# A change to a kernel

A Trainium2 kernel in Tile for eight cores. Each change is traced through the code before it is run; then its result is given, and at the end why.

## The inputs

From the reference program:

~~~python
D_MODEL = 1024
BATCH = 1
SEQ = 512
DEPTH = 1
NORM_EPS = 1e-6
D_FF = 2816
ATTN_HEAD_DIM = 64
ATTN_HEADS_PER_GROUP = 4
ATTN_GROUPS = ((128, 1), (512, 4), (2048, 16))
N_ATTN_GROUPS = 3
ATTN_WIDTH = N_ATTN_GROUPS * ATTN_HEADS_PER_GROUP * ATTN_HEAD_DIM
ATTN_OUT_WIDTH = ATTN_HEADS_PER_GROUP * ATTN_HEAD_DIM
ROPE_THETA = 500000.0
ROPE_DIM = ATTN_HEAD_DIM // 4
RWKV_HEAD_DIM = 64
RWKV_WIDTH = D_MODEL
RWKV_HEADS = RWKV_WIDTH // RWKV_HEAD_DIM
DECAY_LORA = 64
ICLR_LORA = 64
GATE_LORA = 160
RWKV_GN_EPS = 64e-5
RWKV_STREAM = 3 * RWKV_WIDTH + DECAY_LORA + ICLR_LORA + GATE_LORA
IN_COLS = 3 * ATTN_WIDTH + RWKV_STREAM + 2 * D_MODEL
kernel_name = 'hybrid_dilated_attn_rwkv7_macaron'
_drawn_inputs = setup_float32
def setup_float32(seed: int = 0) -> dict:
    key = jax.random.key(0)
    ks = iter(jax.random.split(key, 40))
    f32 = jnp.float32
    def nrm(shape, scale):
        return jax.random.normal(next(ks), shape, f32) * scale
    def gain(shape):
        return 1.0 + 0.05 * jax.random.normal(next(ks), shape, f32)
    L, D, F = DEPTH, D_MODEL, D_FF
    RW, H, N = RWKV_WIDTH, RWKV_HEADS, RWKV_HEAD_DIM
    return {
        'x': nrm((BATCH, SEQ, D), 1.0),
        'ffn1_norm': gain((L, D)),
        'ffn1_w_gate': nrm((L, D, F), D ** -0.5),
        'ffn1_w_up': nrm((L, D, F), D ** -0.5),
        'ffn1_w_down': nrm((L, F, D), F ** -0.5),
        'mix_norm': gain((L, D)),
        'w_in': nrm((L, D, IN_COLS), D ** -0.5),
        'gate_bias': nrm((L, 2 * D), 0.1),
        'attn_w_up': nrm((L, ATTN_OUT_WIDTH, D), ATTN_OUT_WIDTH ** -0.5),
        'rwkv_mu': jax.random.uniform(next(ks), (L, RWKV_STREAM), f32),
        'rwkv_w0': jax.random.uniform(next(ks), (L, RW), f32, -6.0, -1.0),
        'rwkv_w2': nrm((L, DECAY_LORA, RW), 0.1 * DECAY_LORA ** -0.5),
        'rwkv_a0': nrm((L, RW), 0.1),
        'rwkv_a2': nrm((L, ICLR_LORA, RW), 0.1 * ICLR_LORA ** -0.5),
        'rwkv_g2': nrm((L, GATE_LORA, RW), GATE_LORA ** -0.5),
        'rwkv_k_k': 0.85 + 0.05 * jax.random.normal(next(ks), (L, RW), f32),
        'rwkv_k_a': gain((L, RW)),
        'rwkv_r_k': nrm((L, H, N), 0.1),
        'rwkv_ln_w': gain((L, RW)),
        'rwkv_ln_b': nrm((L, RW), 0.02),
        'rwkv_w_out': nrm((L, RW, D), RW ** -0.5),
        'w_o': nrm((L, D, D), D ** -0.5),
        'ffn2_norm': gain((L, D)),
        'ffn2_w_gate': nrm((L, D, F), D ** -0.5),
        'ffn2_w_up': nrm((L, D, F), D ** -0.5),
        'ffn2_w_down': nrm((L, F, D), F ** -0.5),
        'final_norm': gain((D,)),
    }
def setup_float32(seed=0):
    import zlib
    import numpy as np
    out = dict(_drawn_inputs(seed))
    spreads = {}
    factors = {'gate_bias': 4.987,
     'rwkv_w2': 8.0,
     'rwkv_a0': 4.375,
     'rwkv_a2': 4.751,
     'rwkv_k_k': 4.424,
     'rwkv_k_a': 3.643,
     'rwkv_ln_w': 4.351,
     'rwkv_ln_b': 8.0,
     'ffn2_norm': 2.961}
    for name, (base, spread) in spreads.items():
        noise = np.random.default_rng([zlib.crc32(name.encode()), seed]).standard_normal(out[name].shape)
        drawn = base * np.exp(spread * noise) if base else spread * noise
        out[name] = jnp.asarray(drawn.astype(out[name].dtype))
    for name, factor in factors.items():
        out[name] = (out[name] * factor).astype(out[name].dtype)
    return out
def setup_inputs():
    return {k: jnp.asarray(v).astype(jnp.bfloat16) for k, v in setup_float32(0).items()}
~~~

## The kernel

This version passes the check below. Parts that the changes do not touch are left out, as marked.

~~~python
import numpy as np
import concourse.bass as bass
from concourse import mybir
FP = mybir.dt.float32
BF = mybir.dt.bfloat16
AF = mybir.ActivationFunctionType
OP = mybir.AluOpType
ALL = ("core_a", "core_b", "hbm")
GROUPS = [list(range(8))]
DBG_NAMES = []
DBG = False
S, D, F = 512, 1024, 2816
FC = F // 8
EPS = 1e-6
GN_EPS = 64e-5
EXPM05 = float(np.exp(-0.5))
PIECES = ((0, 128), (128, 128), (256, 96))
C_R, C_K, C_V, C_L, C_G = 2304, 3328, 4352, 5376, 5664
def input_shard_spec():
    col3 = (None, None, ALL)
    row2 = (None, ALL)
    return {
        "ffn1_w_gate": col3, "ffn1_w_up": col3, "ffn1_w_down": col3,
        "ffn2_w_gate": col3, "ffn2_w_up": col3, "ffn2_w_down": col3,
        "attn_w_up": col3, "rwkv_w2": col3, "rwkv_a2": col3, "rwkv_g2": col3,
        "rwkv_w_out": col3, "w_o": col3,
        "rwkv_w0": row2, "rwkv_a0": row2, "rwkv_k_k": row2, "rwkv_k_a": row2,
        "rwkv_ln_w": row2, "rwkv_ln_b": row2, "mix_norm": row2, "ffn2_norm": row2,
        "rwkv_r_k": (None, ALL, None), "final_norm": (ALL,),
    }
def _bf16(a):
    import ml_dtypes
    return np.ascontiguousarray(a).astype(ml_dtypes.bfloat16)
def _constants():
# ... lines 35 to 51 left out
    P, J = pl[:, None], i64[None, :]
# ... lines 53 to 68 left out
    def rope(pos):
        ang = pos[None, :].astype(np.float64) * inv[:, None]
        c = np.ones((64, len(pos)))
        s = np.zeros((64, len(pos)))
        c[0:8] = c[8:16] = np.cos(ang)
        s[0:8] = s[8:16] = np.sin(ang)
        return np.concatenate([c, c], 0), np.concatenate([s, s], 0)
# ... lines 76 to 94 left out
def kernel(tc, ins, outs):
    nc = tc.nc
    V, A, T, G, SP = nc.vector, nc.scalar, nc.tensor, nc.gpsimd, nc.sync
# ... lines 98 to 101 left out
    HS = (slice(0, 64), slice(64, 128))
    PAT = "R p f -> S p R f"
    LNEXP = "natural_log_exp_and_others"
    def dbg(name, ap):
        if DBG:
            t = nc.dram_tensor("dbg_" + name, list(ap.shape), ap.dtype)
            DBG_NAMES.append("dbg_" + name)
            SP.dma_start(out=t[tuple(slice(None) for _ in ap.shape)], in_=ap)
    ET = mybir.EngineType
    def after(inst, *others, sync=False):
        cls = mybir.DependencyClass.Sync if sync else mybir.DependencyClass.NoSync
        for o in others:
            tc.add_manual_dep(inst.ins, o.ins.name, mybir.DependencyInfo(cls, mybir.DependencyReason.SCHED_ONLY), reason="order")
        return inst
    from contextlib import ExitStack
    with ExitStack() as es:
        sb = es.enter_context(tc.sbuf_pool(name="sb", bufs=1))
        wk = es.enter_context(tc.sbuf_pool(name="wk", bufs=2))
        ps = es.enter_context(tc.psum_pool(name="ps", bufs=1))
        pcur = [sb]
        def st(shape, dt, name, tag=None, pool=None):
            return (pool or pcur[0]).tile(shape, dt, name=name, tag=tag or name)
        def scope(name):
            return tc.sbuf_pool(name=name, bufs=1, reuse_waits="tile")
        def pj(shape=(128, 512), dt=FP):
            return ps.tile(list(shape), dt, name="pj", tag="pj", bufs=3)
        def pkk(shape=(128, 512), dt=FP):
            return ps.tile(list(shape), dt, name="pkk", tag="pkk", bufs=1)
        def ph(H, shape=(128, 512), dt=FP):
            return ps.tile(list(shape), dt, name=f"ph{H}", tag=f"ph{H}", bufs=2)
        pid = SP.partition_id()
        pidg = G.partition_id()
        half_sp = SP.snap(pid % 2)
        j_sp = SP.snap(pid // 2)
        half_g = G.snap(pidg % 2)
        p1 = scope("p1")
        p1p = p1.__enter__()
        xf = ins["x"].rearrange("b s d -> (b s) d")
        xn = st([128, 4, 1024], BF, "xn", pool=p1p)
        idb = st([128, 256], BF, "idb")
        A.dma_start(out=idb[:], in_=cid_d[:, :])
# ... lines 143 to 145 left out
        A.dma_start(out=grow[:], in_=ins["ffn1_norm"][0].rearrange("(a b) -> a b", a=8))
# ... lines 147 to 156 left out
        def vload(names, ap, n=128):
            i = len(vidx)
            for q, nm in enumerate(names):
                vidx[nm] = i + q
            G.dma_start(out=vrow[i:i + len(names), 0:n], in_=ap)
# ... lines 162 to 169 left out
        def load_down(name, src, pool, deps=None):
            w = st([128, 3, 8, 128], BF, name, pool=pool)
            v = src.rearrange("(r f) d -> f r d", r=8)
            for i, (o, n) in enumerate(PIECES):
                d = SP.dma_start(out=w[0:n, i, :, :], in_=v[o:o + n, :, :])
                if deps:
                    after(d, *deps, sync=True)
            return w
        wd1 = load_down("wd1", ins["ffn1_w_down"][0], p1p)
        cm = st([128, main_np.shape[1]], BF, "cm")
        def K(name):
            o, n = offs[name]
            return cm[:, o:o + n]
        win = ins["w_in"][0].rearrange("(k p) c -> p k c", p=128)
        w_lora = st([128, 8, 288], BF, "w_lora")
        SP.dma_start(out=w_lora[:], in_=win[:, :, C_L:C_L + 288])
        w_rkv = st([128, 3, 8, 128], BF, "w_rkv")
        SP.dma_start(out=w_rkv[:, 0], in_=win[:, :, bass.ds(pid * 128 + C_K, 128)])
        def mm(out, lhsT, rhs, start=True, stop=True):
            return T.matmul(out, lhsT=lhsT, rhs=rhs, start=start, stop=stop)
# ... lines 190 to 192 left out
        def rsqrt(out, in_, ei, scale=1.0):
            a = A.activation(out, in_, AF.Ln, scale=scale, bias=eps[0:in_.shape[0], ei:ei + 1])
            b = A.activation(out, out, AF.Exp, scale=-0.5)
            return a, b
        def coll(bufs, sems):
            return tc.collective(replica_groups=GROUPS, shared_outs=bufs, sems=sems)
        def send(cc, sem, out, in_, pat=PAT):
            inc = cc.remote_dma_broadcast_einops(out, in_, remote_sem=sem, repeat=pat)
            cc.wait_inc(sem, inc, acquire=[out])
        mpe = tc.manual_schedule(engines={ET.PE})
        mpe.__enter__()
# ... lines 204 to 213 left out
        for t in range(4):
            junk = wk.tile([128, 1024], BF, name="junk", tag="b2k", bufs=2)
# ... lines 216 to 228 left out
        def token_scales():
            for q in range(2):
                mm(pr1[:], onesf[:], dg[:, q].rearrange("p a b -> p (a b)"), q == 0, q == 1)
            V.tensor_copy(rsb1[:], pr1[:])
        def ffn_hidden(cc, sems, halls, h, wgu, rsb, tag, first, mid=None):
            hids = []
            for i, (o, n) in enumerate(PIECES):
                pg, pu = pj(), pj()
                PH = ((pg, o), (pu, FC + o))
                lo, hi = (0, 256), (256, 512)
                if i == 0:
                    seq = [(PH[0], lo), (PH[0], hi), (PH[1], lo), (PH[1], hi)] if first else [(PH[0], lo), (PH[1], lo), (PH[0], hi), (PH[1], hi)]
                elif i == 1:
                    seq = [(PH[0], (0, 512)), (PH[1], (0, 512))]
                else:
                    seq = [(PH[0], lo), (PH[1], lo), (PH[0], hi), (PH[1], hi)]
                for q, ((p_, wo), (c0, c1)) in enumerate(seq):
                    for k in range(8):
                        mm(p_[0:n, c0:c1], wgu[:, k, wo:wo + n], h[:, k, c0:c1], k == 0, k == 7)
                    if i == 0 and q in ((1,) if first else (1, 2)):
                        mid()
                sg = wk.tile([128, 512], BF, name="sg", tag="sg")
                hid = wk.tile([128, 512], BF, name="hid" + tag, tag=f"hid{i}", bufs=1)
                gs = wk.tile([128, 512], FP, name="gs", tag="f32", bufs=2)
                for c0, c1 in ((lo, hi) if i == 2 else ((0, 512),)):
                    cs_ = slice(c0, c1)
                    V.tensor_tensor(gs[0:n, cs_], pg[0:n, cs_], rsb[0:n, cs_], OP.mult)
                    silu = A.activation(sg[0:n, cs_], gs[0:n, cs_], AF.Silu)
                    V.tensor_tensor(sg[0:n, cs_], sg[0:n, cs_], rsb[0:n, cs_], OP.mult)
                    V_last = V.tensor_tensor(hid[0:n, cs_], pu[0:n, cs_], sg[0:n, cs_], OP.mult)
                    si = i + (1 if c0 and i == 2 else 0)
                    send(cc, sems[si], halls[i][0:n, :, cs_], hid[0:n, cs_])
                    ffn_hidden.last = V_last
            return silu
        ones16 = st([8, 128], BF, "ones16")
# ... lines 264 to 266 left out
        def send_ss(cc, sem, x, ssall, n=512):
            sq = wk.tile([128, 512], BF, name="sq", tag="sq")
            pq = ph(1, [1, 512])
            sso = wk.tile([1, 512], BF, name="sso", tag="sso", bufs=1)
            for c0 in range(0, n, 256):
                c = slice(c0, c0 + 256)
                A.activation(sq[:, c], x[:, c], AF.Square)
                mm(pq[0:1, c], ones_c[:], sq[:, c])
                last = A.copy(sso[:, c], pq[0:1, c])
            send(cc, sem, ssall, sso[:, 0:n], "R p f -> S (R p) f")
            return last
        def token_rs(ssall, out, n=512):
            pb = ph(0)
            mm(pb[:, 0:n], ones16[:], ssall[:, 0:n])
            t = wk.tile([128, 512], FP, name="lnrs", tag="f32", bufs=2)
            a = A.activation(t[:, 0:n], pb[:, 0:n], AF.Ln, bias=eps[:, 0:1])
            return pb, (a, A.activation(out, t[:, 0:n], AF.Exp, scale=-0.5))
# ... lines 284 to 287 left out
        halls = [st([128, 8, 512], BF, f"halla{i}", pool=p1p) for i in range(3)]
        vec = st([128, 32], FP, "vec")
        vd = st([128, 8], FP, "vd")
        def vc(name, n=128):
            i = vidx[name]
            return vec[0:n, i:i + 1]
# ... lines 294 to 334 left out
        def late(out, in_):
            after(SP.dma_start(out=out, in_=in_), ssi, sync=True)
# ... lines 337 to 341 left out
        def load_at(sls):
            for sl, (part, g) in sls:
                late(w_at[:, :, sl, :], win[:, :, bass.ds(j_sp * 64 + part * 768 + g * 256, 64)])
        slots = list(enumerate(((1, 0), (2, 0), (0, 1), (0, 2), (1, 1), (1, 2), (2, 1), (2, 2), (0, 0))))
# ... lines 346 to 380 left out
        rsbh = st([128, 512], BF, "rsbh")
        def proj(wfn, n=128, rhs=None, out=None, src=None):
            p = pj() if out is None else out
            for k in range(8):
                mm(p[0:n, :] if out is None else p, wfn(k), src[:, k, :] if rhs is None else rhs(k), k == 0, k == 7)
            return p
        def shift_post(ab, name):
            V.tensor_tensor(ab, ab, rsbh[:].unsqueeze(1).broadcast_to([128, 2, 512]), OP.mult)
            o = st([128, 512], BF, name)
            V.tensor_copy(o[:, 0:1], ab[:, 0, 0:1])
            V.tensor_tensor(o[:, 1:512], ab[:, 0, 1:512], ab[:, 1, 0:511], OP.add)
            return o
        def shift_norm(p, mu, omc, n, name):
            t1 = wk.tile([128, 512], BF, name="t1", tag="d", bufs=2)
            A.activation(t1[0:n, :], p[0:n, :], AF.Copy, scale=omc)
            o = st([128, 512], BF, name)
            V.tensor_copy(o[0:n, 0:1], t1[0:n, 0:1])
            V.scalar_tensor_tensor(o[0:n, 1:512], p[0:n, 0:511], mu, t1[0:n, 1:512], OP.mult, OP.add)
            return o
        c3 = lambda ap: ap.rearrange("p (m i) -> p m i", i=64)
# ... lines 401 to 403 left out
        e1 = st([128, 8, 65], BF, "e1")
        G.memset(e1[:, :, 0:1], 1.0)
        abs_ = [oall[:, 2 * i:2 * i + 2, :] for i in range(4)]
# ... lines 407 to 414 left out
        e2 = st([128, 512], BF, "e2")
        pc = st([128, 8], FP, "pc")
        at = st([128, 512], BF, "at")
        bt = st([128, 512], BF, "bt")
        kf = st([128, 512], BF, "kf")
        rt = st([128, 512], BF, "rt")
        kt = st([128, 512], BF, "kt")
        def raw(p, wfn, H):
            for k in range(8):
                r = mm(p[:, H * 256:(H + 1) * 256], wfn(k), xall[:, k, H * 256:(H + 1) * 256], k == 0, k == 7)
            return r
        def pre(i, part, p, H, col, eng):
            hs = slice(0, 512) if H is None else slice(H * 256, (H + 1) * 256)
            if eng is A:
                A.activation(abs_[i][:, part, hs], p[:, hs], AF.Copy, scale=col)
            else:
                V.tensor_scalar(abs_[i][:, part, hs], p[:, hs], col, None, OP.mult)
        WL, WK, WR, WV = (lambda k: w_lora[:, k, 0:128]), (lambda k: w_rkv[:, 0, k, :]), (lambda k: w_rkv[:, 1, k, :]), (lambda k: w_rkv[:, 2, k, :])
        ml, mk_, mr, mv = vc("mu_l0"), vc("mu_k"), vc("mu_r"), vc("mu_v")
        ol, ok_, or_, ov = om[:, 4:5], om[:, 5:6], om[:, 0:1], om[:, 1:2]
        def xnorm(e, k):
            e.tensor_tensor(xh[:, k, :], xall[:, k, :], rsbh[:], OP.mult)
        mae = tc.manual_schedule(engines={ET.Activation, ET.DVE, ET.Pool})
        mae.__enter__()
        HB = (slice(0, 256), slice(256, 512))
# ... lines 440 to 454 left out
        raw(p_k, WK, 1)
        pre(1, 0, p_k, 1, ok_, A)
        pre(1, 1, p_k, 1, mk_, V)
        A.activation(zl0[0:64, :], zl0[0:64, :], AF.Tanh)
        p_r = pj()
        raw(p_r, WR, 0)
        raw(p_r, WR, 1)
        kz = shift_post(abs_[1], "kz")
        pu_ = ph(0)
        mm(pu_[:], w2[0:64, :], zl0[0:64, :])
        thw = wk.tile([128, 512], FP, name="thw", tag="f32", bufs=2)
        A.activation(thw[:], pu_[:], AF.Tanh, scale=0.5, bias=vd[:, 0:1])
        pa_ = ph(1)
        mm(pa_[:], w2[64:128, :], zl0[64:128, :])
        A.activation(tha[:], pa_[:], AF.Tanh, scale=0.5, bias=vd[:, 1:2])
        A.preload_act_table_set(LNEXP)
        kk = wk.tile([128, 512], BF, name="kk", tag="kk", bufs=1)
        V.tensor_scalar(kk[:], kz[:], vc("rwkv_k_k"), None, OP.mult)
        ksq = wk.tile([128, 512], BF, name="ksq", tag="sq")
        V.tensor_tensor(ksq[:], kk[:], kk[:], OP.mult)
        p_v = pj()
        raw(p_v, WV, 0)
        pk = ph(0)
        mm(pk[:], blk, ksq[:])
        raw(p_v, WV, 1)
        lw = wk.tile([128, 512], FP, name="lw", tag="f32", bufs=2)
        V.tensor_scalar(lw[:], thw[:], 1.0, -0.5 * EXPM05, OP.add, OP.mult)
        rm = rmask[:].rearrange("p a b -> p (a b)")
        def scan(H):
            V.tensor_tensor_scan(cs[:, HB[H]], rm[:, HB[H]], lw[:, HB[H]], 0.0, OP.mult, OP.add)
        scan(0)
        inv = wk.tile([128, 512], FP, name="inv", tag="inv", bufs=1)
# ... lines 487 to 489 left out
        invh = wk.tile([128, 512], BF, name="invh", tag="d", bufs=2)
        A.activation(invh[:], inv[:], AF.Exp, scale=-0.5, bias=eps[:, 3:4])
        nak = wk.tile([128, 512], BF, name="nak", tag="d", bufs=2)
        V.tensor_scalar(nak[:], tha[:], -0.5, -0.5, OP.mult, OP.add)
        V.tensor_scalar(kf[:], tha[:], vd[:, 2:3], vd[:, 3:4], OP.mult, OP.add)
        xnorm(V, 0)
        V.tensor_tensor(kn[:], kk[:], invh[:], OP.mult)
        xnorm(V, 1)
        V.tensor_tensor(nak[:], nak[:], kn[:], OP.mult)
        for H in range(2):
            A.activation(e1[:, 4 * H:4 * H + 4, 1:65], c3(cs[:, HB[H]]), AF.Exp)
            A.activation(e2[:, HB[H]], cs[:, HB[H]], AF.Exp, scale=-1.0)
        A.activation(pc[:], c3(cs[:])[:, :, 63], AF.Exp)
        A.preload_act_table_set("exp_and_others")
        def decayed(H):
            V.tensor_tensor(c3(at[:, HB[H]]), c3(kn[:, HB[H]]), e1[:, 4 * H:4 * H + 4, 0:64], OP.mult)
            V.tensor_tensor(bt[:, HB[H]], nak[:, HB[H]], e2[:, HB[H]], OP.mult)
        decayed(0)
        decayed(1)
        pre(2, 0, p_r, None, or_, A)
        pre(2, 1, p_r, None, mr, A)
        pre(3, 0, p_v, None, ov, A)
        pre(3, 1, p_v, None, mv, A)
        def b4(name, n=4, w=64):
            return K(name).unsqueeze(1).broadcast_to([128, n, w])
        def f4(ap):
            return ap.rearrange("p n h i -> p (n h) i")
        big, bigK, nat, ATs, cur, aoff, az, Wt = [{} for _ in range(8)]
        def tk(H, n, c):
            o = H * 256 + n * 128 + c * 64
            return slice(o, o + 64)
        def b4c(name, o, w, n=2):
            return K(name)[:, o:o + w].unsqueeze(1).broadcast_to([128, n, w])
        def stage_A(H):
            B = st([128, 2, 2, 2, 64], BF, f"big{H}")
            ATc = st([128, 2, 2, 64], BF, f"ATc{H}")
            T0 = st([128, 2, 2, 2, 64], BF, f"T0{H}")
            ps_ = [ph(H, [128, 2, 2, 64]) for _ in range(2)]
            for h in range(2):
                for n in range(2):
                    for c in range(2):
                        t = tk(H, n, c)
                        mm(ps_[h][HS[c], n, 0, :], at[HS[h], t], bt[HS[h], t])
                        mm(ps_[h][HS[c], n, 1, :], bt[HS[h], t], at[HS[h], t])
            return lambda: mask_A(H, B, ATc, T0, ps_)
        def mask_A(H, B, ATc, T0, ps_):
            for h in range(2):
                V.tensor_tensor(B[:, :, h].rearrange("p n a i -> p n (a i)"), ps_[h][:].rearrange("p n a i -> p n (a i)"), b4c("mab", 0, 128), OP.mult)
            big[H] = B
            V.tensor_tensor(f4(ATc[:]), B[:, :, :, 1, :].rearrange("p n h i -> p (n h) i"), b4("m4t"), OP.mult)
            V.tensor_tensor(f4(T0[:, 1]), f4(ATc[:]), b4("eye64"), OP.add)
            ATs[H] = ATc
            cur[H] = T0
        def stage_off(H, s):
            aoff[H, s] = st([128, 2, 2, 64], BF, f"aoff{H}{s}")
            G.tensor_tensor(f4(aoff[H, s][:]), big[H][:, :, :, 1, :].rearrange("p n h i -> p (n h) i"), b4(f"mk{s}"), OP.mult)
        def item_K(H, h):
            if h == 0:
                bigK[H] = st([128, 2, 2, 3, 64], BF, f"bigK{H}")
            p = pkk([128, 2, 3, 64])
            for n in range(2):
                for c in range(2):
                    t = tk(H, n, c)
                    mm(p[HS[c], n, 0, :], kt[HS[h], t], at[HS[h], t])
                    mm(p[HS[c], n, 1, :], kt[HS[h], t], rt[HS[h], t])
                    mm(p[HS[c], n, 2, :], bt[HS[h], t], rt[HS[h], t])
            V.tensor_tensor(bigK[H][:, :, h].rearrange("p n a i -> p n (a i)"), p[:].rearrange("p n a i -> p n (a i)"), b4c("mkr", 0, 192), OP.mult)
        def item_N(H):
            N_ = st([128, 4, 2, 128], BF, f"nat{H}")
            p = pkk([128, 4, 2, 128], BF)
            for q, src in enumerate((bt, kt, vz, at)):
                for n in range(2):
                    o = H * 256 + n * 128
                    T.transpose(p[:, q, n, :], src[:, o:o + 128], ident)
            A.copy(N_[:], p[:])
            nat[H] = N_
        def item_Z(H):
            Z = st([128, 2, 2, 64], BF, f"Z{H}")
            p = pkk([128, 2, 2, 64])
            for n in range(2):
                for c in range(2):
                    for h in range(2):
                        mm(p[HS[c], n, h, :], bigK[H][HS[c], n, h, 0, :], nat[H][HS[c], 2, n, HS[h]])
            A.copy(Z[:], p[:])
            az[H] = Z
        def each(H, f):
            for n in range(2):
                for c in range(2):
                    for h in range(2):
                        f(n, c, h)
        def round_X(H, s):
            pX = ph(H, [128, 2, 2, 64])
            T_ = cur[H]
            if s == 1:
                each(H, lambda n, c, h: mm(pX[HS[c], n, h, :], ATs[H][HS[c], n, h, :], big[H][HS[c], n, h, 0, :]))
            else:
                each(H, lambda n, c, h: mm(pX[HS[c], n, h, :], aoff[H, s][HS[c], n, h, :], T_[HS[c], 0, n, h, :]))
            X = wk.tile([128, 2, 2, 64], BF, name="X", tag=f"X{H}", bufs=2)
            V.tensor_tensor(f4(X[:]), f4(pX[:]), b4("eye64"), OP.add)
            return X
        def round_T(H, s, X):
            T_ = cur[H]
            last = s == 32
            pT = ph(H, [128, 2, 2, 2, 64])
            if not last:
                each(H, lambda n, c, h: mm(pT[HS[c], 0, n, h, :], T_[HS[c], 1, n, h, :], X[HS[c], n, h, :]))
            each(H, lambda n, c, h: mm(pT[HS[c], 1, n, h, :], X[HS[c], n, h, :], T_[HS[c], 1, n, h, :]))
            nT = wk.tile([128, 2, 2, 2, 64], BF, name="nT", tag=f"nT{H}", bufs=2)
            q = slice(1, 2) if last else slice(0, 2)
            A.copy(nT[:, q], pT[:, q])
            cur[H] = nT
        MT = st([128, 8, 64], BF, "MT")
        Np = st([128, 8, 64], FP, "Np")
        GT = st([128, 8, 64], BF, "GT")
        Y12 = st([128, 8, 64], BF, "Y12")
        Sst = st([128, 8, 64], BF, "Sst")
        def par(t, H, c):
            return t[:].rearrange("p (H n c) i -> p H n c i", H=2, c=2)[:, H, :, c, :]
        def stage_W(H):
            W = st([128, 2, 2, 2, 64], BF, f"W{H}")
            p = ph(H, [128, 2, 2, 2, 64])
            each(H, lambda n, c, h: mm(p[HS[c], 0, n, h, :], cur[H][HS[c], 1, n, h, :], nat[H][HS[c], 3, n, HS[h]]))
            each(H, lambda n, c, h: mm(p[HS[c], 1, n, h, :], cur[H][HS[c], 1, n, h, :], az[H][HS[c], n, h, :]))
            A.copy(W[:], p[:])
            Wt[H] = W
        def stage_M(H):
            W, N_ = Wt[H], nat[H]
            for c in range(2):
                p = ph(H, [128, 2, 2, 64])
                for n in range(2):
                    for h in range(2):
                        mm(p[HS[h], 0, n, :], W[HS[c], 0, n, h, :], N_[HS[c], 0, n, HS[h]])
                        mm(p[HS[h], 1, n, :], N_[HS[c], 0, n, HS[h]], W[HS[c], 1, n, h, :], True, False)
                        mm(p[HS[h], 1, n, :], N_[HS[c], 1, n, HS[h]], N_[HS[c], 2, n, HS[h]], False, True)
                V.tensor_tensor(par(MT, H, c), p[:, 0], b4("eye64", 2), OP.add)
                pcv = pc[:].rearrange("p (H n c) -> p H n c", H=2, c=2)[:, H, :, c]
                V.tensor_tensor(par(Np, H, c), p[:, 1], pcv.unsqueeze(2).broadcast_to([128, 2, 64]), OP.mult)
        def stage_G(H, c):
            W, N_ = Wt[H], nat[H]
            p = pkk([128, 2, 2, 64])
            for n in range(2):
                for h in range(2):
                    mm(p[HS[h], 0, n, :], W[HS[c], 0, n, h, :], bigK[H][HS[c], n, h, 2, :])
                    mm(p[HS[h], 1, n, :], W[HS[c], 1, n, h, :], bigK[H][HS[c], n, h, 2, :], True, False)
                    mm(p[HS[h], 1, n, :], N_[HS[c], 2, n, HS[h]], bigK[H][HS[c], n, h, 1, :], False, True)
            V.tensor_tensor(par(GT, H, c), p[:, 0], rt[:].rearrange("p (H n c i) -> p H n c i", H=2, c=2, i=64)[:, H, :, c, :], OP.add)
            A.copy(par(Y12, H, c), p[:, 1])
        def state(m):
            if m == 0:
                V.tensor_copy(Sst[:, 1, :], Np[:, 0, :])
                return
            p = ph(m // 4, [128, 64])
            for h in range(2):
                mm(p[HS[h], :], MT[HS[h], m, :], Sst[HS[h], m, :])
            V.scalar_tensor_tensor(Sst[:, m + 1, :], p[:], pc[:, m:m + 1], Np[:, m, :], OP.mult, OP.add)
        orw = st([128, 512], BF, "orw")
        fillers = []
        def stage_Y(H):
            hs = HB[H]
            Yb = st([128, 4, 64], BF, f"Yb{H}")
            p = ph(H, [128, 4, 64])
            for q in range(4):
                m = H * 4 + q
                if m:
                    for h in range(2):
                        mm(p[HS[h], q, :], Sst[HS[h], m, :], GT[HS[h], m, :])
            q0 = 1 if H == 0 else 0
            V.tensor_tensor(Yb[:, q0:4], p[:, q0:4], Y12[:, H * 4 + q0:H * 4 + 4], OP.add)
            if H == 0:
                V.tensor_copy(Yb[:, 0], Y12[:, 0])
            yield
            pce = ph(H, [128, 256])
            mm(pce[:], K("cen"), Yb[:].rearrange("p m i -> p (m i)"))
            ysq = wk.tile([128, 256], BF, name="ysq", tag="ysq")
            A.activation(ysq[:], pce[:], AF.Square)
            yield
            pvv = ph(H, [128, 256])
            mm(pvv[:], K("blkm"), ysq[:])
            rst = wk.tile([128, 256], FP, name="rst", tag="rst")
            rsqrt(rst[:], pvv[:], 1)
            yield
            yn = wk.tile([128, 256], BF, name="yn", tag="yn")
            V.tensor_tensor(yn[:], pce[:], rst[:], OP.mult)
            V.scalar_tensor_tensor(yn[:], yn[:], vc("rwkv_ln_w"), bon[:, hs], OP.mult, OP.add)
            V.scalar_tensor_tensor(orw[:, hs], yn[:], vc("rwkv_ln_b"), gg[:, hs], OP.add, OP.mult)
            send(cc, sems[H], oall[:, :, hs], orw[:, hs])
        bon = st([128, 512], BF, "bon")
        gg = st([128, 512], BF, "gg")
        ato = st([64, 256], BF, "ato")
        def projg(out, wfn, rhs):
            for q, k in enumerate((2, 3, 4, 5, 6, 7, 0, 1)):
                mm(out, wfn(k), rhs(k), q == 0, q == 7)
                yield out.shape[-1] * 0.00052
# ... lines 683 to 690 left out
        v12n = st([128, 2, 128], BF, "v12n")
        cosp, sinp = cpc[:, 0:256], cpc[:, 256:512]
        amask = lambda rr: cpc[:, 512 + rr * 768:512 + (rr + 1) * 768]
        xq = w_rkv[:, 0:2].rearrange("p a k c -> p (a k c)").rearrange("p (k a c) -> p k a c", k=8, a=2)
        xv = xh[:].rearrange("p k (l r) -> p k l r", r=4)
        done = set()
        zls = {}
        def stream_p():
            for rr in range(2):
                G.tensor_copy(xq[:, :, rr, :], xv[:, :, :, bass.ds(half_g * 2 + rr, 1)].rearrange("p k l r -> p k (l r)"))
            xhr = lambda k: xh[:, k, :]
            xqr = lambda k: xq[:, k, :, :].rearrange("p a b -> p (a b)")
            wsl = lambda a, b: (lambda k: w_at[:, k, a:b, :].rearrange("p a b -> p (a b)"))
            pkv = pj()
            yield from projg(pkv[:], wsl(0, 2), xhr)
            A.copy(kv0[:], pkv[:])
            for i, (n, nm_, c0) in enumerate(((128, "mu_l1", 128), (32, "mu_l2", 256))):
                pz = pj()
                yield from projg(pz[0:n, :], lambda k: w_lora[:, k, c0:c0 + n], xhr)
                zls[i] = shift_norm(pz, vc(nm_, n), om[0:n, 2 + i:3 + i], n, f"zl{i + 1}")
            done.add("zl")
            pqk = pj()
            yield from projg(pqk[:, 0:256], wsl(2, 4), xqr)
            yield from projg(pqk[:, 256:512], wsl(4, 6), xqr)
            A.copy(qk[:].rearrange("p a b -> p (a b)"), pqk[:])
            pqv = pj()
            yield from projg(pqv[:, 0:256], wsl(6, 8), xqr)
            yield from projg(pqv[0:64, 256:512], wsl(8, 9), xqr)
            A.copy(v12[:], pqv[:, 0:256])
            A.copy(q0[:], pqv[0:64, 256:512])
            done.add("qkv")
        def rope(x, xo_, n, N, cos, sin, two):
            v = (lambda ap: ap.rearrange("p (a b) -> p a b", a=2)) if two else (lambda ap: ap)
            G.tensor_tensor(v(xo_), v(x), cos, OP.mult)
            p = pj()
            mm(p[0:n, 0:N], K("perm")[0:n, 0:n], x)
            t = wk.tile([128, 512], BF, name="rp", tag="rp")
            V.tensor_tensor(v(t[0:n, 0:N]), v(p[0:n, 0:N]), sin, OP.mult)
            yield
            V.tensor_tensor(xo_, xo_, t[0:n, 0:N], OP.add)
        def stream_q():
# ... lines 732 to 746 left out
            for g in range(2):
                G.tensor_copy(qz[HS[g], g, :], qkr[HS[g], 0:256])
            yield
            next(r3)
            pv = pj([128, 2, 128], BF)
            for t in range(2):
                T.transpose(pv[:, t, :], v12[:, t * 128:(t + 1) * 128], ident)
            A.copy(v12n[:], pv[:])
            next(r2, None)
            yield
            next(r3, None)
            yield
            s1 = pj()
            s0 = [pj(), pj()]
            nm = [wk.tile([128, 8], FP, name="nm", tag="nm") for _ in range(2)]
            for rr in range(2):
                qs = slice(rr * 128, (rr + 1) * 128)
                s1r = s1[:, rr * 256:(rr + 1) * 256]
                mm(s1r, ident, amask(rr)[:, 512:768], True, False)
                for g in range(2):
                    mm(s1r[:, g * 128:(g + 1) * 128], qz[:, g, qs], qkr[:, 256 + rr * 128:256 + (rr + 1) * 128], False, g == 1)
                mm(s0[rr][:], ident, amask(rr)[:, 0:512], True, False)
                mm(s0[rr][:], q0r[:, qs], k0r[:], False, True)
                V.reduce_max(nm[rr][:, 1:2], s1r, axis=mybir.AxisListType.X)
                yield
# ... lines 772 to 774 left out
            for rr in range(2):
                n_ = nm[rr]
                pr = wk.tile([128, 768], BF, name="pr", tag="pr")
# ... lines 778 to 784 left out
            for rr in range(2):
# ... lines 786 to 793 left out
                prT = wk.tile([128, 6, 128], BF, name="prT", tag="prT")
                A.copy(prT[:], pp[:])
                prTs.append(prT)
            yield
            for rr in range(2):
                qs = slice(rr * 128, (rr + 1) * 128)
                pat = pj([64, 128])
                for t in range(6):
                    lv = v0n[:, t, :] if t < 4 else v12n[:, rr, (t - 4) * 64:(t - 3) * 64]
                    mm(pat[:], lv, prTs[rr][:, t, :], t == 0, t == 5)
                V.tensor_copy(ato[:, qs], pat[:])
                yield
            send(cc, sems[2], atall[:], ato[:])
            done.add("att")
        A_tables = []
        def stream_z():
            while "zl" not in done:
                yield
            yield
            for i, n in enumerate((128, 32)):
                z = zls[i]
                A.activation(z[0:n, :], z[0:n, :], AF.Tanh, scale=0.5)
            A_tables.append(1)
            rk = wk.tile([128, 512], BF, name="rk", tag="rk", bufs=1)
# ... lines 818 to 833 left out
        credit = [0.0]
        def fill(us, q=True):
            if q:
                next(sz_, None)
                next(sq_, None)
            credit[0] += us
            while credit[0] > 0:
                c = next(sp_, None)
                if c is None:
                    credit[0] = 0.0
                    break
                credit[0] -= c
        fill(1.6)
        mA0, mA1 = stage_A(0), stage_A(1)
        mA0()
        SS = (1, 4, 8, 16, 32)
        fill(0.3)
        X0 = round_X(0, 1)
        mA1()
        stage_off(0, 4)
        fill(0.5)
        X1 = round_X(1, 1)
        stage_off(1, 4)
        for s_ in (8,):
            for H in range(2):
                stage_off(H, s_)
        rz = st([128, 512], BF, "rz")
        vz = st([128, 512], BF, "vz")
        def r_mult(i, H, e):
            ab = abs_[i][:, :, HB[H]]
            e.tensor_tensor(ab, ab, rsbh[:, HB[H]].unsqueeze(1).broadcast_to([128, 2, 256]), OP.mult)
        def r_add(i, o, e):
            e.tensor_copy(o[:, 0:1], abs_[i][:, 0, 0:1])
            e.tensor_tensor(o[:, 1:512], abs_[i][:, 0, 1:512], abs_[i][:, 1, 0:511], OP.add)
        for H in range(2):
            r_mult(3, H, G)
        r_add(3, vz, G)
        for s_ in (16, 32):
            for H in range(2):
                stage_off(H, s_)
        jobs = iter([
            lambda: r_mult(2, 0, V), lambda: r_mult(2, 1, V), lambda: r_add(2, rz, V),
            lambda: V.tensor_tensor(kf[:], kf[:], kz[:], OP.mult),
            lambda: (V.tensor_tensor(c3(rt[:]), c3(rz[:]), e1[:, :, 1:65], OP.mult), V.tensor_tensor(kt[:], kf[:], e2[:], OP.mult)),
            lambda: item_K(0, 0), lambda: item_K(0, 1), lambda: item_N(0), lambda: item_Z(0), lambda: item_N(1)])
        for q, sr in enumerate(SS):
            round_T(0, sr, X0)
            if q:
                X1 = round_X(1, sr)
            next(jobs)()
            fill(0.45)
            round_T(1, sr, X1)
            if q < 4:
                X0 = round_X(0, SS[q + 1])
            next(jobs)()
            fill(0.45)
        stage_W(0)
        item_K(1, 0)
        fill(0.4)
        stage_M(0)
        state(0)
        item_K(1, 1)
        fill(0.2)
        state(1)
        item_Z(1)
        fill(0.4)
        stage_W(1)
        state(2)
        stage_G(0, 0)
        fill(0.4)
        stage_M(1)
        state(3)
        stage_G(0, 1)
        fill(0.4)
        state(4)
        stage_G(1, 0)
        fill(0.4)
        state(5)
        stage_G(1, 1)
        y0 = stage_Y(0)
        next(y0)
        fill(0.4)
        state(6)
        next(y0)
        fill(0.4)
        y1 = stage_Y(1)
        next(y1)
        while "z" not in done:
            fill(0.4)
        A.preload_act_table_set(LNEXP)
        next(y0)
        fill(0.3)
        next(y1)
        cc2 = coll([oall[:], mall[:], atall[:], x2all[:], ss2all[0][:], ss2all[1][:]], 9)
        cc = cc2.__enter__()
        sems = list(cc.sems)
        next(y0, None)
        fill(0.3)
        next(y1)
        fill(0.5)
        next(y1, None)
        gates = []
        for i in range(2):
            pgt = ph(i)
            for k in range(8):
                mm(pgt[:], w_g[:, i, k, :], xh[:, k, :], k == 0, k == 7)
                if k % 4 == 3:
                    next(sq_, None)
            gates.append(pgt)
        while "att" not in done:
# ... lines 944 to 960 left out
        for H in range(2):
# ... lines 962 to 965 left out
            mR = wk.tile([128, 256], BF, name="mR", tag="mR")
# ... lines 967 to 971 left out
        for H in range(2):
# ... lines 973 to 976 left out
        for H in range(2):
# ... lines 978 to 980 left out
            V.scalar_tensor_tensor(x2[:, hs], pxs[H][:], 0.5, x1[:, hs], OP.mult, OP.add)
            send_ss(cc, sems[7 + H], x2[:, hs], ss2all[H][:], 256)
        dbg("x2", x2[:])
        A.copy(x2b[:], x2[:])
# ... lines 985 to 987 left out
        pcur[0] = p2p = p2.__enter__()
        halls = [st([128, 8, 512], BF, f"hallb{i}") for i in range(3)]
        fall = st([128, 8, 4, 129], BF, "fall")
        cc3 = coll([h[:] for h in halls] + [fall[:]], 6)
        cc = cc3.__enter__()
        sems = list(cc.sems)
        rs_i = iter(range(2))
        def token_scales2():
            H = next(rs_i)
            token_rs(ss2all[H], rsb2[:, H * 256:(H + 1) * 256], 256)
            if H == 1:
                A.preload_act_table_set("silu_and_others")
        if True:
            hid2 = ffn_hidden(cc, sems, halls, x2all, wgu2, rsb2, "b", False, mid=token_scales2)
# ... lines 1002 to 1008 left out
        fin = st([128, 4, 129], BF, "fin")
        fss = st([128, 4], FP, "fss")
        of = outs[0].rearrange("b s d -> (b s) d")
        n = PIECES[2][1]
        tlf = after(A.preload_act_table_set(LNEXP), hid2)
        for t in range(4):
            for r in range(8):
                mm(pf[t][:], halls[2][0:n, r, t * 128:(t + 1) * 128], wd2[0:n, 2, r, :], False, r == 7)
            junk = wk.tile([128, 128], BF, name="fj", tag="fj")
            after(A.activation(junk[:], pf[t][:], AF.Square, accum_out=fss[:, t:t + 1]), tlf)
            V.tensor_tensor(fin[:, t, 0:128], pf[t][:], gfin[:], OP.mult)
            V.tensor_copy(fin[:, t, 128:129], fss[:, t:t + 1])
            if t % 2:
                send(cc, sems[4 + t // 2], fall[:, :, t - 1:t + 1, :], fin[:, t - 1:t + 1, :], "R p t f -> S p R t f")
        fs = st([128, 2, 4], FP, "fs")
        for u in range(2):
            V.reduce_sum(fs[:, u, 0:2], fall[:, :, 2 * u:2 * u + 2, 128].rearrange("p r t -> p t r"), axis=mybir.AxisListType.X)
            rsqrt(fs[:, u, 2:4], fs[:, u, 0:2], 2, 1.0 / 1024)
            for t in (2 * u, 2 * u + 1):
                ot = st([128, 8, 128], BF, f"ot{t}")
                V.tensor_scalar(ot[:], fall[:, :, t, 0:128], fs[:, u, 2 + t % 2:3 + t % 2], None, OP.mult)
                SP.dma_start(out=of[t * 128:(t + 1) * 128, :], in_=ot[:].rearrange("p r d -> p (r d)"))
        cc3.__exit__(None, None, None)
# ... lines 1032 to 1035 left out
~~~

## The check

Each version is built for the chip and then run in the instruction-level simulator with its race detector on. The run must end, and the outputs must be finite and agree with the reference within bounds. A version can fail by a data race, a semaphore race, a deadlock, NaN or inf, wrong values, a read of memory that it has not written, or a refusal by the build. The simulator fills memory that was never written with NaN and refuses most reads of bytes that still belong to an earlier tile. Tile gives a tile its slot at its first write; tiles of one tag take their slots in the order in which the code first writes them, while other ready work may be reordered; a deadlock over slots is found when the kernel is built.

## Change 1, to the kernel above

~~~diff
--- before.py
+++ after.py
@@ -133,7 +133,7 @@
         pidg = G.partition_id()
         half_sp = SP.snap(pid % 2)
         j_sp = SP.snap(pid // 2)
-        half_g = G.snap(pidg % 2)
+        half_t = T.snap(T.partition_id() % 2)
         p1 = scope("p1")
         p1p = p1.__enter__()
         xf = ins["x"].rearrange("b s d -> (b s) d")
@@ -231,7 +231,7 @@
                 mm(pr1[:], onesf[:], dg[:, q].rearrange("p a b -> p (a b)"), q == 0, q == 1)
             V.tensor_copy(rsb1[:], pr1[:])
         def ffn_hidden(cc, sems, halls, h, wgu, rsb, tag, first, mid=None):
-            hids = []
+            sit = iter(sems)
             for i, (o, n) in enumerate(PIECES):
                 pg, pu = pj(), pj()
                 PH = ((pg, o), (pu, FC + o))
@@ -245,19 +245,18 @@
                 for q, ((p_, wo), (c0, c1)) in enumerate(seq):
                     for k in range(8):
                         mm(p_[0:n, c0:c1], wgu[:, k, wo:wo + n], h[:, k, c0:c1], k == 0, k == 7)
-                    if i == 0 and q in ((1,) if first else (1, 2)):
+                    if i == 0 and q in ((1,) if first else (0, 1)):
                         mid()
                 sg = wk.tile([128, 512], BF, name="sg", tag="sg")
                 hid = wk.tile([128, 512], BF, name="hid" + tag, tag=f"hid{i}", bufs=1)
                 gs = wk.tile([128, 512], FP, name="gs", tag="f32", bufs=2)
-                for c0, c1 in ((lo, hi) if i == 2 else ((0, 512),)):
+                for c0, c1 in ((lo, hi) if i == 2 or (i == 0 and not first) else ((0, 512),)):
                     cs_ = slice(c0, c1)
                     V.tensor_tensor(gs[0:n, cs_], pg[0:n, cs_], rsb[0:n, cs_], OP.mult)
                     silu = A.activation(sg[0:n, cs_], gs[0:n, cs_], AF.Silu)
                     V.tensor_tensor(sg[0:n, cs_], sg[0:n, cs_], rsb[0:n, cs_], OP.mult)
                     V_last = V.tensor_tensor(hid[0:n, cs_], pu[0:n, cs_], sg[0:n, cs_], OP.mult)
-                    si = i + (1 if c0 and i == 2 else 0)
-                    send(cc, sems[si], halls[i][0:n, :, cs_], hid[0:n, cs_])
+                    send(cc, next(sit), halls[i][0:n, :, cs_], hid[0:n, cs_])
                     ffn_hidden.last = V_last
             return silu
         ones16 = st([8, 128], BF, "ones16")
@@ -459,6 +458,7 @@
         p_r = pj()
         raw(p_r, WR, 0)
         raw(p_r, WR, 1)
+        pre(2, 0, p_r, None, or_, A)
         kz = shift_post(abs_[1], "kz")
         pu_ = ph(0)
         mm(pu_[:], w2[0:64, :], zl0[0:64, :])
@@ -468,6 +468,18 @@
         mm(pa_[:], w2[64:128, :], zl0[64:128, :])
         A.activation(tha[:], pa_[:], AF.Tanh, scale=0.5, bias=vd[:, 1:2])
         A.preload_act_table_set(LNEXP)
+        pre(2, 1, p_r, None, mr, A)
+        rz = st([128, 512], BF, "rz")
+        vz = st([128, 512], BF, "vz")
+        def r_mult(i, H, e):
+            ab = abs_[i][:, :, HB[H]]
+            e.tensor_tensor(ab, ab, rsbh[:, HB[H]].unsqueeze(1).broadcast_to([128, 2, 256]), OP.mult)
+        def r_add(i, o, e):
+            e.tensor_copy(o[:, 0:1], abs_[i][:, 0, 0:1])
+            e.tensor_tensor(o[:, 1:512], abs_[i][:, 0, 1:512], abs_[i][:, 1, 0:511], OP.add)
+        for H in range(2):
+            r_mult(2, H, G)
+        r_add(2, rz, G)
         kk = wk.tile([128, 512], BF, name="kk", tag="kk", bufs=1)
         V.tensor_scalar(kk[:], kz[:], vc("rwkv_k_k"), None, OP.mult)
         ksq = wk.tile([128, 512], BF, name="ksq", tag="sq")
@@ -492,6 +504,7 @@
         nak = wk.tile([128, 512], BF, name="nak", tag="d", bufs=2)
         V.tensor_scalar(nak[:], tha[:], -0.5, -0.5, OP.mult, OP.add)
         V.tensor_scalar(kf[:], tha[:], vd[:, 2:3], vd[:, 3:4], OP.mult, OP.add)
+        V.tensor_tensor(kf[:], kf[:], kz[:], OP.mult)
         xnorm(V, 0)
         V.tensor_tensor(kn[:], kk[:], invh[:], OP.mult)
         xnorm(V, 1)
@@ -500,16 +513,14 @@
             A.activation(e1[:, 4 * H:4 * H + 4, 1:65], c3(cs[:, HB[H]]), AF.Exp)
             A.activation(e2[:, HB[H]], cs[:, HB[H]], AF.Exp, scale=-1.0)
         A.activation(pc[:], c3(cs[:])[:, :, 63], AF.Exp)
+        pre(3, 0, p_v, None, ov, A)
+        pre(3, 1, p_v, None, mv, A)
         A.preload_act_table_set("exp_and_others")
         def decayed(H):
             V.tensor_tensor(c3(at[:, HB[H]]), c3(kn[:, HB[H]]), e1[:, 4 * H:4 * H + 4, 0:64], OP.mult)
             V.tensor_tensor(bt[:, HB[H]], nak[:, HB[H]], e2[:, HB[H]], OP.mult)
         decayed(0)
         decayed(1)
-        pre(2, 0, p_r, None, or_, A)
-        pre(2, 1, p_r, None, mr, A)
-        pre(3, 0, p_v, None, ov, A)
-        pre(3, 1, p_v, None, mv, A)
         def b4(name, n=4, w=64):
             return K(name).unsqueeze(1).broadcast_to([128, n, w])
         def f4(ap):
@@ -691,24 +702,16 @@
         v12n = st([128, 2, 128], BF, "v12n")
         cosp, sinp = cpc[:, 0:256], cpc[:, 256:512]
         amask = lambda rr: cpc[:, 512 + rr * 768:512 + (rr + 1) * 768]
-        xq = w_rkv[:, 0:2].rearrange("p a k c -> p (a k c)").rearrange("p (k a c) -> p k a c", k=8, a=2)
         xv = xh[:].rearrange("p k (l r) -> p k l r", r=4)
         done = set()
         zls = {}
         def stream_p():
-            for rr in range(2):
-                G.tensor_copy(xq[:, :, rr, :], xv[:, :, :, bass.ds(half_g * 2 + rr, 1)].rearrange("p k l r -> p k (l r)"))
             xhr = lambda k: xh[:, k, :]
-            xqr = lambda k: xq[:, k, :, :].rearrange("p a b -> p (a b)")
+            xqr = lambda k: xv[:, k, :, bass.ds(half_t * 2, 2)].rearrange("p l r -> p r l")
             wsl = lambda a, b: (lambda k: w_at[:, k, a:b, :].rearrange("p a b -> p (a b)"))
             pkv = pj()
             yield from projg(pkv[:], wsl(0, 2), xhr)
             A.copy(kv0[:], pkv[:])
-            for i, (n, nm_, c0) in enumerate(((128, "mu_l1", 128), (32, "mu_l2", 256))):
-                pz = pj()
-                yield from projg(pz[0:n, :], lambda k: w_lora[:, k, c0:c0 + n], xhr)
-                zls[i] = shift_norm(pz, vc(nm_, n), om[0:n, 2 + i:3 + i], n, f"zl{i + 1}")
-            done.add("zl")
             pqk = pj()
             yield from projg(pqk[:, 0:256], wsl(2, 4), xqr)
             yield from projg(pqk[:, 256:512], wsl(4, 6), xqr)
@@ -719,6 +722,11 @@
             A.copy(v12[:], pqv[:, 0:256])
             A.copy(q0[:], pqv[0:64, 256:512])
             done.add("qkv")
+            for i, (n, nm_, c0) in enumerate(((128, "mu_l1", 128), (32, "mu_l2", 256))):
+                pz = pj()
+                yield from projg(pz[0:n, :], lambda k: w_lora[:, k, c0:c0 + n], xhr)
+                zls[i] = shift_norm(pz, vc(nm_, n), om[0:n, 2 + i:3 + i], n, f"zl{i + 1}")
+            done.add("zl")
         def rope(x, xo_, n, N, cos, sin, two):
             v = (lambda ap: ap.rearrange("p (a b) -> p a b", a=2)) if two else (lambda ap: ap)
             G.tensor_tensor(v(xo_), v(x), cos, OP.mult)
@@ -803,6 +811,8 @@
                     mm(pat[:], lv, prTs[rr][:, t, :], t == 0, t == 5)
                 V.tensor_copy(ato[:, qs], pat[:])
                 yield
+            while "cc" not in done:
+                yield
             send(cc, sems[2], atall[:], ato[:])
             done.add("att")
         A_tables = []
@@ -846,91 +856,75 @@
         fill(1.6)
         mA0, mA1 = stage_A(0), stage_A(1)
         mA0()
+        stage_off(0, 4)
         SS = (1, 4, 8, 16, 32)
-        fill(0.3)
+        fill(0.6)
         X0 = round_X(0, 1)
         mA1()
-        stage_off(0, 4)
+        r_mult(3, 0, G)
+        stage_off(1, 4)
+        r_mult(3, 1, G)
+        stage_off(0, 8)
+        r_add(3, vz, G)
+        for H, s_ in ((1, 8), (0, 16), (1, 16), (0, 32), (1, 32)):
+            stage_off(H, s_)
         fill(0.5)
-        X1 = round_X(1, 1)
-        stage_off(1, 4)
-        for s_ in (8,):
-            for H in range(2):
-                stage_off(H, s_)
-        rz = st([128, 512], BF, "rz")
-        vz = st([128, 512], BF, "vz")
-        def r_mult(i, H, e):
-            ab = abs_[i][:, :, HB[H]]
-            e.tensor_tensor(ab, ab, rsbh[:, HB[H]].unsqueeze(1).broadcast_to([128, 2, 256]), OP.mult)
-        def r_add(i, o, e):
-            e.tensor_copy(o[:, 0:1], abs_[i][:, 0, 0:1])
-            e.tensor_tensor(o[:, 1:512], abs_[i][:, 0, 1:512], abs_[i][:, 1, 0:511], OP.add)
-        for H in range(2):
-            r_mult(3, H, G)
-        r_add(3, vz, G)
-        for s_ in (16, 32):
-            for H in range(2):
-                stage_off(H, s_)
-        jobs = iter([
-            lambda: r_mult(2, 0, V), lambda: r_mult(2, 1, V), lambda: r_add(2, rz, V),
-            lambda: V.tensor_tensor(kf[:], kf[:], kz[:], OP.mult),
-            lambda: (V.tensor_tensor(c3(rt[:]), c3(rz[:]), e1[:, :, 1:65], OP.mult), V.tensor_tensor(kt[:], kf[:], e2[:], OP.mult)),
-            lambda: item_K(0, 0), lambda: item_K(0, 1), lambda: item_N(0), lambda: item_Z(0), lambda: item_N(1)])
+        def job_rk():
+            V.tensor_tensor(c3(rt[:]), c3(rz[:]), e1[:, :, 1:65], OP.mult)
+            V.tensor_tensor(kt[:], kf[:], e2[:], OP.mult)
+        none = lambda: None
+        jobs = iter([job_rk, lambda: item_K(0, 0), lambda: item_K(0, 1), lambda: item_K(1, 0), lambda: item_K(1, 1),
+                     none, lambda: item_N(0), lambda: item_N(1), lambda: item_Z(0), lambda: item_Z(1)])
         for q, sr in enumerate(SS):
             round_T(0, sr, X0)
-            if q:
-                X1 = round_X(1, sr)
+            X1 = round_X(1, sr)
             next(jobs)()
-            fill(0.45)
-            round_T(1, sr, X1)
+            fill(0.5)
             if q < 4:
                 X0 = round_X(0, SS[q + 1])
+            else:
+                stage_W(0)
+            round_T(1, sr, X1)
             next(jobs)()
-            fill(0.45)
-        stage_W(0)
-        item_K(1, 0)
-        fill(0.4)
+            fill(0.5)
         stage_M(0)
         state(0)
-        item_K(1, 1)
         fill(0.2)
         state(1)
-        item_Z(1)
-        fill(0.4)
         stage_W(1)
+        fill(0.3)
         state(2)
+        stage_M(1)
+        fill(0.2)
+        state(3)
         stage_G(0, 0)
-        fill(0.4)
-        stage_M(1)
-        state(3)
+        fill(0.2)
+        state(4)
         stage_G(0, 1)
-        fill(0.4)
-        state(4)
+        fill(0.2)
+        state(5)
         stage_G(1, 0)
-        fill(0.4)
-        state(5)
+        fill(0.3)
+        state(6)
         stage_G(1, 1)
         y0 = stage_Y(0)
         next(y0)
-        fill(0.4)
-        state(6)
+        fill(0.3)
+        y1 = stage_Y(1)
+        next(y1)
         next(y0)
-        fill(0.4)
-        y1 = stage_Y(1)
+        fill(0.3)
         next(y1)
         while "z" not in done:
             fill(0.4)
-        A.preload_act_table_set(LNEXP)
-        next(y0)
-        fill(0.3)
-        next(y1)
         cc2 = coll([oall[:], mall[:], atall[:], x2all[:], ss2all[0][:], ss2all[1][:]], 9)
         cc = cc2.__enter__()
         sems = list(cc.sems)
+        done.add("cc")
+        A.preload_act_table_set(LNEXP)
+        next(y0)
+        next(y1)
         next(y0, None)
-        fill(0.3)
-        next(y1)
-        fill(0.5)
         next(y1, None)
         gates = []
         for i in range(2):
@@ -988,7 +982,7 @@
         pcur[0] = p2p = p2.__enter__()
         halls = [st([128, 8, 512], BF, f"hallb{i}") for i in range(3)]
         fall = st([128, 8, 4, 129], BF, "fall")
-        cc3 = coll([h[:] for h in halls] + [fall[:]], 6)
+        cc3 = coll([h[:] for h in halls] + [fall[:]], 7)
         cc = cc3.__enter__()
         sems = list(cc.sems)
         rs_i = iter(range(2))
@@ -1019,7 +1013,7 @@
             V.tensor_tensor(fin[:, t, 0:128], pf[t][:], gfin[:], OP.mult)
             V.tensor_copy(fin[:, t, 128:129], fss[:, t:t + 1])
             if t % 2:
-                send(cc, sems[4 + t // 2], fall[:, :, t - 1:t + 1, :], fin[:, t - 1:t + 1, :], "R p t f -> S p R t f")
+                send(cc, sems[5 + t // 2], fall[:, :, t - 1:t + 1, :], fin[:, t - 1:t + 1, :], "R p t f -> S p R t f")
         fs = st([128, 2, 4], FP, "fs")
         for u in range(2):
             V.reduce_sum(fs[:, u, 0:2], fall[:, :, 2 * u:2 * u + 2, 128].rearrange("p r t -> p t r"), axis=mybir.AxisListType.X)
~~~

### Trace

1. Hunks in order.
- `half_g` on Pool becomes `half_t = T.snap(...)`, a PE register.
- `ffn_hidden`: semaphores come from `sit`; `mid()` runs at q 0 and 1 in the second FFN; piece 0 of the second FFN is sent in two halves.
- `pre(2,..)`, `rz`, `vz`, `r_mult`, `r_add` move up; rz is now built on Pool, from `abs_[2]`.
- `kf*kz` moves up on DVE; `pre(3,..)` moves ahead of a table preload.
- `xq` goes; matmuls read `xh` through a strided, register-offset view.
- `stream_p`: the two `pz` products (tag `pj`) move behind `done.add("qkv")`.
- `stream_q` waits for `"cc"` before its send.
- The rounds, jobs, states and fills are reordered (`ph0`, `ph1`, `pkk`, `X*`).
- cc3 has 7 semaphores; the last sends use `5 + t // 2`.

2. Semaphores. First FFN: pieces 0, 1, 2lo, 2hi draw 0,1,2,3, as `si` did. Second FFN: 0lo, 0hi, 1, 2lo, 2hi draw 0..4; t=1 gives 5 and t=3 gives 6. Seven in all, none shared.

3. `mid` at q 0 and 1: `rs_i` yields 0, then 1. The second token product is on PE before the hi matmuls, which need x2all's hi half anyway. rsb2's halves are both written before `gs` multiplies. The f32 tag takes two lnrs tiles and then gs; each lnrs is last read by its own Exp. Closed.

4. New rhs: `xv[:, k, :, ds(half_t*2, 2)]` rearranged to `p r l` is [128,2,128], steps 1 and 4 elements, offset 0 or 2. Dim 0 remains the partition dim; 256 columns match `pqk[:, 0:256]`. The old copies took r = half*2+rr in the same order. Every offset is a multiple of 2 bytes, so alignment holds. The Trainium skill does not say whether a register offset on the moving operand is refused. The stride affects speed. Whether any left-out line still names `half_g` or `xq` cannot be told.

5. Moved pieces before the rounds. `kz` is built before `kf*kz`; `abs_[2]` is filled by both `pre(2,..)` before Pool's `r_mult(2,..)`; `rz` is complete before `job_rk`. `vz` comes from `r_add(3, vz, G)`, ahead of `item_N`. Copy is in every table set according to the Trainium skill's ScalarE page, so the changed preload position is harmless.

6. Jobs, two per round. q=0: job_rk, K(0,0). q=1: K(0,1), K(1,0). q=2: K(1,1), none. q=3: N(0), N(1). q=4: Z(0), then `stage_W(0)`, then Z(1). stage_W(0) needs cur[0] after s=32, nat[0] and az[0]: all exist. stage_W(1) follows Z(1). X0 for the next round precedes round_T(1,..), but its tags are those of H=0. stage_G(0,0) follows W(0). Stage Y(1) reads states up to m=7, written by state(6). Names close.

7. Stage Y and cc: before cc2 each generator is advanced twice (Yb, pce); after cc2 opens, a third step gives pvv and a fourth reaches `send(cc, sems[H], ...)`. stream_q's send loops on `"cc"`, added after `sems = list(cc.sems)`. Closed.

8. The `pj` tag has `bufs=3`. Question: who holds those slots while stream_q runs? Formerly `"qkv"` was the end of stream_p, so no projection remained open afterwards. Now two `pz` tiles follow. `projg` spreads eight matmuls over eight yields, so a `pz` is half accumulated across many fills. stream_q's `s1 = pj(); s0 = [pj(), pj()]` wants all three slots.

9. Running `fill` by hand. Costs: 512 columns 0.26624, 256 columns 0.13312. Cumulative: pkv yields 1-8, 2.130; pqk 9-24, 4.260; pqv 25-40, 6.390; pz1 41-48, 8.520; pz2 49-56, 10.650. Fill credits: #1 1.6, #2 2.2, #3 2.7, the ten round fills #4 3.2 through #13 7.7, then #14 7.9, #15 8.2, #16 8.4, #17 8.6, #18 8.8, #19 9.1, #20 9.4, #21 9.7, and the z loop: #22 10.1, #23 10.5, #24 10.9.
- At #10 (6.2), 39 yields are used; at #11 (6.7), 42. So `"qkv"` is added inside #11 and pz1 gets its first write there.
- At #16, 48 yields: pz1's last matmul. At #17, the 49th resume emits pz1's shift_norm and pz2's first matmul.
- At #23, 56 yields. pz2's shift_norm comes in #24.
So an open `pz` exists from #11 to #24.

10. stream_q steps before stream_p within each fill. Its start (partly left out) presumably gates on `"qkv"`, the only visible purpose of that mark; then its first step is #12. Call X the fill that ends with the qz copies. Then X+1: r3, pv; X+2: r3; X+3: s1 and s0[0] first written; X+5: s0[1] first written.
- X=12: s1 and s0[0] at #15 beside pz1, all three slots taken. At #17 s0[1] can get pz1's slot once pz1's shift_norm has read it: all eight matmuls are issued. Then pz2's first write in #17 finds s1, s0[0] and s0[1] held.
- X=13: s1 and s0[0] at #16 beside pz1; pz2's first write in #17 can get pz1's slot, since all eight matmuls and the shift_norm that reads them are emitted ahead of it. Then s0[1] at #18 finds s1, s0[0] and pz2 holding the slots.
- X=14 to 18: s1 and s0[0] hold two slots, pz2 the third, and s0[1] again precedes pz2's remaining matmuls.

11. Could s0[0] or s1 be freed first? Their last readers come after the loop, no earlier than the next fill. For X=12, between #17 and #18 the main code emits state(4) and `stage_G(0, 1)`: PE matmuls behind pz2's stuck write, then `A.copy(par(Y12, H, c), p[:, 1])` on ACT, ahead of any exp of s0[0]. For X=13, state(5) is emitted before #19 with `stage_G(1, 0)`, same shape. ACT is strict FIFO by the Trainium skill's TensorE page, and matmuls start in program order; the whole is under `manual_schedule` of PE and, through `mae`, of ACT, DVE and Pool. So the release waits on PE work that waits on the slot.

12. What would escape this cycle: seven or more left-out yields before the qz copies, which puts s0[1] at #24 or later. About fifteen lines are left out there, so that is possible but unlikely. An open `pz` plus rope and pv tiles needs only one or two further slots, so those steps go through.

13. Weighing. Values, semaphores and names close as far as printed. The one break is the reordering of `pz` after `"qkv"`: a half-accumulated pj tile interleaved with three simultaneously live pj tiles on three slots. Such a cycle would be met at build time, before any value is formed. The forecast is a slot deadlock; the remaining doubt is the hidden head of stream_q.

Verdict before the run: it deadlocks (chance of passing: 24 in 100).

### Result

The version deadlocked.

~~~text
concourse.bass_interp.DeadlockException: Deadlock detected!
Tile pj_1376 (needed by I-1435, InstMatmult from kernel.py::189) is waiting for a slot of tag 'pj' (without tag= or offset=, a tile's tag is its name) of pool 'ps' (bufs=3); all of that tag's slots are held by pj_1374, pj_1375, pj_1390.
If the tiles on a line above must be live at the same time, raise bufs= for their tag or give some of them another tag.
Core 0, ins I-1436, InstMatmult from kernel.py::189 deadlocked waiting for instruction I-1435, InstMatmult from kernel.py::189 to start in instruction I-1436
Core 0, ins I-1438, InstMatmult from kernel.py::189 deadlocked waiting for instruction I-1436, InstMatmult from kernel.py::189 to start in instruction I-1438
Core 0, ins I-1442, InstTensorScalarPtr from kernel.py::655 deadlocked waiting for instruction I-1441, InstMatmult from kernel.py::189 to complete in instruction I-1442
Core 0, ins I-1442, InstTensorScalarPtr from kernel.py::655 deadlocked waiting for instruction I-1440, InstMatmult from kernel.py::189 to complete in instruction I-1442
Core 0, ins I-1446, InstMatmult from kernel.py::189 deadlocked waiting for instruction I-1444, InstMatmult
~~~

## Trying a fix

Steps 8 to 11 found it: `pj_1376` is `s0[1]`, `pj_1374` and `pj_1375` are `s1` and `s0[0]`, and the later `pj_1390` is likely `pz2`, unfinished behind I-1435. The scores must start after `"z"`, which also excludes stream_z's hidden use of `pj`.

~~~diff
--- before.py
+++ after.py
@@ -765,4 +765,6 @@
             next(r3, None)
             yield
+            while "z" not in done:
+                yield
             s1 = pj()
             s0 = [pj(), pj()]
~~~

`"z"` follows `"zl"`, so both `pz` tiles are complete and their readers emitted before three score tiles are live. The stream waits holding no `pj` tile, and the main loop already runs until `"z"`. The gate and attention loops can then drain the stream, much as in the passing kernel. Remaining risks are a hidden dependence of stream_z on the scores and a race or wrong value from the other moves that the deadlock hid. Chance of passing: 80 in 100.

The patched version passed the check.

The run confirms that the wait on `"z"` ends the slot deadlock; the patched version was not run on a chip. It cures the fault; both `pz` tiles are finished at `"zl"`, but that alone does not show that a start there is enough. `stream_z`'s use of `pj` is a guess at left-out lines. Given up is the overlap of the scores with `stream_z`; a gate on `"zl"` was not tested.

## Why change 1 failed

The deciding rule is the one stated under "The check": a tile takes its slot at its first write, and a deadlock over slots is found when the kernel is built. Before the change, both `pz` products came ahead of the attention query projections, and `done.add("qkv")` was the last line of `stream_p`. No projection of that stream was left open after it.

On a chip. The build stops while the instructions are being ordered, so no program exists and nothing reaches a chip.

The trace in hindsight. The forecast was right, by the right cause. Steps 8 to 10 decided it: an open `pz` beside three `pj` requests. The credit sums recount: 39 yields at #10, 42 at #11, 48 at #16, 56 at #23.

Step 10 left X open because the head of `stream_q` is left out. The id of `pj_1390`, only 16 above that of `s1`, makes it likely that `s1` was created in #17, just before the second `pz`, which is X=14. Step 11 worked out only 12 and 13. The escape in step 12 did not occur. Step 4's register-offset operand also stands in the patched version, so the build takes it and the check passes with it.

To carry over. When a generator's work is moved behind the flag that starts another generator, count the tiles of each shared tag that can then be live together, a half-accumulated one included, against `bufs`, and check whether the work that frees them is emitted behind the waiting write.
